# A change to a kernel

A Trainium2 kernel in raw Bass. Each change is traced through the code before it is run; then its result is given, and at the end why.

## The inputs

From the reference program:

~~~python
D_MODEL = 1024
BATCH = 1
SEQ = 256
DEPTH = 2
CHUNK = 64
PLE_DIM = 256
RMS_EPS = 1e-6
LRU_WIDTH = D_MODEL // 2
LRU_BLOCKS = 8
LRU_BLOCK = LRU_WIDTH // LRU_BLOCKS
CONV_WIDTH = 4
LRU_C = 8.0
ATT_HEADS = 8
ATT_HEAD_DIM = 64
ATT_WIDTH = ATT_HEADS * ATT_HEAD_DIM
IDX_HEADS = 8
IDX_DIM = 64
MAX_TOP_K = 256
Q_BLOCK = 128
N_BUCKETS = 32
MAX_DISTANCE = 128
EV_SPLIT = (LRU_WIDTH, LRU_WIDTH, ATT_WIDTH, ATT_WIDTH, ATT_WIDTH, IDX_HEADS * IDX_DIM, IDX_DIM, IDX_HEADS)
EV_IN = LRU_WIDTH * 2 + ATT_WIDTH * 3 + IDX_HEADS * IDX_DIM + IDX_DIM + IDX_HEADS
EV_OUT = LRU_WIDTH + ATT_WIDTH
RET_HEADS = 8
RET_QK_DIM = D_MODEL // RET_HEADS
RET_V_DIM = 2 * D_MODEL // RET_HEADS
RET_QK_WIDTH = RET_HEADS * RET_QK_DIM
RET_V_WIDTH = RET_HEADS * RET_V_DIM
OD_SPLIT = (RET_QK_WIDTH, RET_QK_WIDTH, RET_V_WIDTH, RET_V_WIDTH)
OD_IN = 2 * RET_QK_WIDTH + 2 * RET_V_WIDTH
ROPE_BASE = 10000.0
GN_EPS = 1e-5
N_GROUPS = 4
EXPERTS_PER_GROUP = 8
TOP_K_EXPERTS = 2
~~~

The reference program's inputs, by name, type and shape:

~~~text
x: float32 [1, 256, 1024]
p: float32 [2, 1, 256, 256]
rel_bias: float32 [32, 8]
mix_norm_g: float32 [2, 1024]
ffn_norm_g: float32 [2, 1024]
ple_norm_g: float32 [2, 1024]
ev_w_in: float32 [1, 1024, 3144]
ev_conv_w: float32 [1, 4, 512]
ev_conv_b: float32 [1, 512]
ev_lru_wa: float32 [1, 8, 64, 64]
ev_lru_ba: float32 [1, 512]
ev_lru_wx: float32 [1, 8, 64, 64]
ev_lru_bx: float32 [1, 512]
ev_lru_lambda: float32 [1, 512]
ev_q_norm_g: float32 [1, 64]
ev_k_norm_g: float32 [1, 64]
ev_w_out: float32 [1, 1024, 1024]
od_w_in: float32 [1, 1024, 6144]
od_gn_g: float32 [1, 2048]
od_w_out: float32 [1, 2048, 1024]
moe_w_group: float32 [2, 1024, 4]
moe_w_expert: float32 [2, 1024, 32]
moe_w_gate: float32 [2, 32, 1024, 512]
moe_w_up: float32 [2, 32, 1024, 512]
moe_w_down: float32 [2, 32, 512, 1024]
ple_w_up: float32 [2, 256, 1024]
ple_w_gate: float32 [2, 1024, 1024]
~~~

## The kernel

This version passes the check below. Parts that the changes do not touch are left out, as marked.

~~~python
from contextlib import ExitStack
import concourse.bass as bass
from concourse import mybir
ALU = mybir.AluOpType
ACT = mybir.ActivationFunctionType
F32 = mybir.dt.float32
I32 = mybir.dt.int32
AX = mybir.AxisListType.X
ds = bass.ds
P = 128
D = 1024
KD = D // P
S = 256
NT = S // P
BLK = 512
SLOT = KD * BLK
RING = 6
NSLOT = 10
DEPTH = 3
SPARE = RING
EARLY = 5
TAIL = NSLOT * SLOT + 2336
NH = 8
HD = 64
CH = 64
TOPK = 64
TOP = 2
NE = 32
NG = 4
EPG = NE // NG
FF = 512
KF = FF // P
PAIRS = 2 * S
TOK = 32
UNITS = S // TOK
QUARTERS = 4
QD = D // QUARTERS
VD = 256
EPS = 1e-6
GN_EPS = 1e-5
GELU_C = 0.7978845608028654
BANKS = 8
VECS = 82
KEPT = 4 * P + PAIRS + 2 * NE + EPG + NH + VECS
REL0 = S - 1
MASK = -1.0e30
TAKEN = -3.0e38
OUTSIDE = -1.0e38
class Loads:
    def __init__(self):
        even = [("iq", 0), ("q", 1), ("xa", 2), ("k", 3), ("ga", 4), ("v", 5), ("out0", 0), ("out1", 1)]
        odd = [("gate0_0", 7), ("gate0_1", 9), ("rq0", 0), ("rq1", 1), ("rk0", 2), ("rk1", 3), ("rv0", 4), ("rv1", 5),
               ("rv2", 0), ("rv3", 1), ("rg0", 2), ("rg1", 3), ("rg2", 4), ("rg3", 5)]
        odd += [(f"rout{c}", c) for c in range(4)]
        self.plain = [even, odd, [("gate1_0", 1), ("gate1_1", 2)]]
        self.at, self.turn, used = {}, {}, [0] * (NSLOT + 1)
        for name, slot in sum(self.plain, [("up0", NSLOT), ("up1", NSLOT)]):
            used[slot] += 1
            self.at[name], self.turn[name] = slot, used[slot]
GATE, UP, DOWN = range(3)
AHEAD = (GATE, DEPTH)
EXPERT_SLOTS = [[[2, 3, 4], [5, 9, 8], [0, 7, 1]], [[4, 5, 9], [8, 7, 0], [1, 2, 3]]]
def turns(l, j):
    return (NE - 1 - j) // DEPTH + 1 if l else 0
def own_turns(l, kind, j):
    return turns(l, j) - l * ((kind, j) == (GATE, 0))
ROTATED = ("rq0", "rq1", "rk0", "rk1")
GATE_LAG, BACK_LAG = 2, 4
HEAD_STEPS = NH + BACK_LAG
def pe_jobs():
    jobs = []
    xt = lambda w: [f"{w}_{c}" for c in range(4)]
    moe = lambda l: ([f"ffnT{l}_00", f"ffnT{l}_01", f"up{l}_00", f"up{l}_01", f"ffnT{l}_10", f"ffnT{l}_11", f"route{l}_0",
                      f"route{l}_1", f"up{l}_10", f"count{l}", f"up{l}_11"] + [f"acc{l}_{q}" for q in range(QUARTERS)])
    after = lambda l: ([f"hT{l}_{t}{c}" for t in range(2) for c in range(2)]
                       + [f"gate{l}_{t}{n}" for t in range(2) for n in range(2)])
    first_tile = ["mixT1_00", "mixT1_01"]
    jobs += xt("mixT0") + ["iq0", "iq1", "ikw", "bias"]
    jobs += ["q0", "q1"] + [f"dots{t}_{c}" for t in range(NT) for c in range(4)] + ["qn0", "qn1", "xa0", "xa1"]
    jobs += ["k0", "k1", "kn0", "kn1", "ga0", "ga1"] + [f"lru{m}" for m in range(4)]
    jobs += ["v0", "v1"] + [f"logit{t}_{c}" for t in range(NT) for c in range(4)]
    jobs += [f"out_{t}{n}" for t in range(2) for n in range(2)]
    jobs += ["probT00_0", "probT00_1", "probT10_0", "probT10_1", "probT11_0", "probT11_1", "pv0", "pv1", "gain0"]
    jobs += moe(0) + after(0) + first_tile
    jobs += ["rq0_0", "rq1_0", "mixT1_10", "mixT1_11", "rq0_1", "rq1_1"]
    for i, w in enumerate(ROTATED):
# ... lines 87 to 111 left out
    bank, turn, used = {}, {}, [0] * BANKS
# ... lines 113 to 123 left out
        bank[name], turn[name] = b, used[b]
    return bank, turn
def trunk(nc, x, ple_norm_g, ev_w_in, ev_w_out, od_w_in, od_w_out, moe_w_gate, moe_w_up, moe_w_down, ple_w_up,
          ple_w_gate, l_kept, l_bias, l_index, l_lru, l_route, l_p, c_rope, c_decay, out):
    loads = Loads()
    JOBS = pe_jobs()
    assert len(set(JOBS)) == len(JOBS)
    BANK, TURN = banks_of(JOBS)
    bias_scratch = nc.dram_tensor("bias_scratch", (NH, BLK), F32).ap()
    bias_copies = nc.dram_tensor("bias_copies", (P, NH * BLK), F32).ap()
    with ExitStack() as ctx:
        def sb(name, shape, dt=F32):
            return ctx.enter_context(nc.sbuf_tensor(name, shape, dt))
        def sem(name):
            return ctx.enter_context(nc.semaphore(name))
# ... lines 139 to 143 left out
        xT = sb("xT", [P, KD, S])
# ... lines 145 to 147 left out
        ident, before, ones, headmean = (cmain[:, i * P:(i + 1) * P] for i in range(4))
# ... lines 149 to 173 left out
        ps = ctx.enter_context(nc.psum_tensor("ps", [P, BANKS, 512], F32))
        def view(off, *dims, base=arena):
            n = 1
            for d in dims:
                n *= d
            assert base is not arena or off + n <= 18720, off + n
            v = base[:, off:off + n]
            names = "abcd"[:len(dims)]
            if len(dims) == 1:
                return v
            return v.rearrange(f"p ({' '.join(names)}) -> p {' '.join(names)}", **dict(zip(names, dims)))
        xT2 = xT[:, :, :].rearrange("p k s -> p (k s)")
        def held(i, k, cols):
            return big[:, i * SLOT:i * SLOT + k * cols].rearrange("p (k n) -> p k n", k=k)
        def slot(name, k, cols):
            return held(loads.at[name], k, cols)
        R = 0
# ... lines 191 to 230 left out
        apart = view(o, NT, TOK); o += 64
        share = view(o, NT, TOK); o += 64
        o = NSLOT * SLOT - RING * SLOT + BLK
        th = view(o, 2, P); o += 256
        hid = view(o, P // KF, KF); o += 128
        hidT = view(o, KF, TOK); o += 128
        shareT = view(o, S); o += 256
        yb = view(o, QD); o += 256
        landed = [sem(f"landed{i}") for i in range(NSLOT + 1)]
        weights_landed = [[sem(f"{w}_landed{j}") for w in ("gate", "up", "down")] for j in range(DEPTH)]
        spare_landed = sem("spare_landed")
        block_read = sem("block_read")
        bank_full = [sem(f"bank_full{i}") for i in range(BANKS)]
        bank_free = [sem(f"bank_free{i}") for i in range(BANKS)]
        h_loaded = [sem(f"h_loaded{t}") for t in range(NT)]
        const_loaded, table_loaded, pT_loaded = sem("const_loaded"), sem("table_loaded"), sem("pT_loaded")
        bias_stored, bias_copied, bias_loaded = sem("bias_stored"), sem("bias_copied"), sem("bias_loaded")
        ikw_loaded = sem("ikw_loaded")
# ... lines 249 to 270 left out
        h_ready = sem("h_ready")
# ... lines 272 to 290 left out
        def bank(name):
            return ps[:, BANK[name], :]
        def full(eng, name):
            eng.wait_ge(bank_full[BANK[name]], TURN[name])
        def emptied(name, ins):
            ins.then_inc(bank_free[BANK[name]], 1)
        def taken(eng, name):
            eng.wait_ge(bank_free[BANK[name]], TURN[name])
        def units(l, e):
            return UNITS * (NE * l + 1) + e * UNITS
        def pick_units(l, e):
            return UNITS * (NE + 1) * l + e * UNITS
        def done(l, e):
            return UNITS * NE * l + e * UNITS
        class Steps:
            def __init__(self, eng, sem):
                self.eng, self.sem, self.n = eng, sem, 0
            def __call__(self, ins):
                self.n += 1
                ins.then_inc(self.sem, 1)
            def sync(self):
                self.eng.wait_ge(self.sem, self.n)
        def bc(ap, axis, shape):
            return ap.unsqueeze(axis).to_broadcast(shape)
        even = ev_w_in[0].rearrange("(k p) n -> p k n", p=P)
        oddw = od_w_in[0].rearrange("(k p) n -> p k n", p=P)
        COL = {"xa": 0, "ga": 512, "q": 1024, "k": 1536, "v": 2048, "iq": 2560}
        eg = [moe_w_gate[l].rearrange("e (p k) n -> p e k n", p=P) for l in range(2)]
        eu = [moe_w_up[l].rearrange("e (p k) n -> p e k n", p=P) for l in range(2)]
        ed = [moe_w_down[l].rearrange("e (p k) n -> p e k n", p=P) for l in range(2)]
        RELEASE = {"iq": "iq1", "q": "q1", "xa": "xa1", "k": "k1", "ga": "ga1", "v": "v1", "out1": "out_11",
# ... lines 322 to 326 left out
        BLOCK_READ = {"out0": 1, "rout0": 2, "rout1": 3, "rout2": 4}
        block = ctx.enter_context(nc.Block())
        @block.sync
        def _(sync):
# ... lines 331 to 348 left out
            def read_by(name):
                if name in BLOCK_READ:
                    sync.wait_ge(block_read, BLOCK_READ[name])
                else:
                    full(sync, RELEASE[name])
            def expert_read(l, kind, e):
                sync.wait_ge(y_full if kind == DOWN else gu_full, units(l, e) + UNITS)
            def slot_free(i):
                if i in holder:
                    how, *what = holder[i]
                    how(*what)
            def plain(name):
                i = loads.at[name]
                slot_free(i)
                dst, src = source(name)
                sync.dma_start(dst, src).then_inc(landed[i], 16)
                holder[i] = read_by, name
            def expert(l, kind, e, j):
                w = (eg, eu, ed)[kind][l]
                dst = held(EXPERT_SLOTS[l][j][kind], *((KF, D) if kind == DOWN else (KD, BLK)))
                sync.dma_start(dst.unsqueeze(1), w[:, ds(e, 1), :, :]).then_inc(weights_landed[j][kind], 16)
            def arena_free(l):
                if l:
                    full(sync, "yT3_1")
                else:
                    taken(sync, "logit1_3")
            for t in range(NT):
                sync.dma_start(h[:, t, :], x[0, t * P:(t + 1) * P, :]).then_inc(h_loaded[t], 16)
# ... lines 377 to 391 left out
            for l in range(2):
                for name, _ in loads.plain[l][RING * (1 - l):]:
                    plain(name)
                for e in range(DEPTH):
                    for kind in range(3):
# ... lines 397 to 400 left out
                        if i < RING:
                            slot_free(i)
                        elif i == RING + 1 and l == 0:
                            full(sync, "pv1")
                        expert(l, kind, e, e)
                if l:
                    full(sync, "rout_11")
                else:
                    full(sync, "pv1")
                sync.dma_start(held(SPARE, KD, BLK), eg[l][:, AHEAD[1], :, :]).then_inc(spare_landed, 16)
                for e in range(DEPTH, DEPTH + 2):
                    for kind in range(3):
                        if (kind, e) != AHEAD:
                            expert_read(l, kind, e - DEPTH)
                            expert(l, kind, e, e % DEPTH)
                with sync.Fori(0, (NE - DEPTH - 2) // DEPTH) as it:
                    for j in range(DEPTH):
                        for kind in range(3):
                            e = it * DEPTH + 2 + j
                            expert_read(l, kind, e)
                            expert(l, kind, e + DEPTH, (2 + j) % DEPTH)
                for e in range(NE - DEPTH, NE):
                    for kind in range(3):
                        holder[EXPERT_SLOTS[l][e % DEPTH][kind]] = expert_read, l, kind, e
            for name, _ in loads.plain[2]:
                plain(name)
            for t in range(NT):
                sync.wait_ge(h_ready, 5 * NT + t + 1)
                sync.dma_start(out[0, t * P:(t + 1) * P, :], h[:, t, :]).then_inc(stored, 16)
            sync.wait_ge(stored, 16 * NT)
        @block.tensor
        def _(pe):
            next_job = [0]
            def begin(name):
                j = next_job[0]
                assert JOBS[j] == name, (JOBS[j], name)
                next_job[0] += 1
                if TURN[name] > 1:
                    pe.wait_ge(bank_free[BANK[name]], TURN[name] - 1)
                return bank(name)
            def end(name, ins):
                ins.then_inc(bank_full[BANK[name]], 1)
            def arrived(name):
                pe.wait_ge(landed[loads.at[name]], 16 * loads.turn[name])
                return name
            def transposes(name, sources, base=0):
                b = begin(name)
                for i, src in enumerate(sources):
                    ins = nc.tensor.transpose(b[:, i * P:(i + 1) * P], src, ident)
                end(name, ins)
            def features(names, w, rhs):
                for half, name in enumerate(names):
                    b = begin(name)
                    for i in range(2):
                        m = 2 * half + i
                        for k in range(KD):
                            ins = nc.tensor.matmul(b[:, i * S:(i + 1) * S], w[:, k, m * P:(m + 1) * P], rhs[:, k, :],
                                                   start=k == 0, stop=k == KD - 1)
                    end(name, ins)
            def tokens(names, w, first=0):
                for t, name in enumerate(names, first):
                    b = begin(name)
                    for k in range(KD):
                        ins = nc.tensor.matmul(b, xT[:, k, t * P:(t + 1) * P], w[:, k, :], start=k == 0,
                                               stop=k == KD - 1)
                    end(name, ins)
            def rows(name, lhs, blocks, kper, tiles=range(NT)):
                part = held_rows(name, tiles, kper)
                for i, blk in enumerate(blocks):
                    part(lhs, blk, i * kper, kper * len(blocks))
            def held_rows(name, tiles=range(NT), kper=4):
                banks = {}
                def part(lhs, blk, k0, kt):
                    w = slot(arrived(blk), kper, D)
                    for t in tiles:
                        for half in range(2):
                            job = f"{name}_{t}{half}"
                            if k0 == 0:
                                banks[job] = begin(job)
                            for kk in range(kper):
                                k = k0 + kk
                                ins = nc.tensor.matmul(banks[job], lhs(k, t), w[:, kk, half * 512:(half + 1) * 512],
                                                       start=k == 0, stop=k == kt - 1)
                            if k == kt - 1:
                                end(job, ins)
                    if blk in BLOCK_READ:
                        ins.then_inc(block_read, 1)
                return part
            def gain_rows(l):
                b = begin(f"gain{l}")
                pe.wait_ge(dgain_ready, l + 1)
                for q in range(QUARTERS):
                    ins = nc.tensor.matmul(b[TOK * q:TOK * q + TOK, 0:QD], ones[:, 0:TOK], dgain[:, 2 * q:2 * q + 2, :],
                                           start=True, stop=True)
                end(f"gain{l}", ins)
            def norm_transposes(name, count, src):
                for c in range(4):
                    if c == 0:
                        pe.wait_ge(*count)
                    transposes(f"{name}_{c}", [src[:, t, k * P:(k + 1) * P] for k in (2 * c, 2 * c + 1)
                                               for t in range(NT)])
# ... lines 502 to 532 left out
            def head_means(names, srcs):
                for i, (name, src) in enumerate(zip(names, srcs)):
                    b = begin(name)
                    taken(pe, src)
                    end(name, nc.tensor.matmul(b, headmean, sq[:, i, :], start=True, stop=True))
# ... lines 538 to 588 left out
            def moe(l):
                def embed(t, half, k):
                    name = f"up{l}_{t}{half}"
                    w = slot(f"up{l}", 2, D)
                    ins = nc.tensor.matmul(bank(name) if k else begin(name), pT[:, l, k, t * P:(t + 1) * P],
                                           w[:, k, half * 512:(half + 1) * 512], start=k == 0, stop=k == 1)
                    if k:
                        end(name, ins)
                def turn_rows(t):
                    pe.wait_ge(xn_ready, NT * (2 * l + 1) + t + 1)
                    for c in range(2):
                        transposes(f"ffnT{l}_{t}{c}", [xn_t[:, t, k * P:(k + 1) * P] for k in range(4 * c, 4 * c + 4)])
                def route(t):
                    for c in range(2):
                        taken(pe, f"ffnT{l}_{t}{c}")
                    b = begin(f"route{l}_{t}")
                    for k in range(KD):
                        ins = nc.tensor.matmul(b[:, 0:NG + NE], xT[:, k, t * P:(t + 1) * P], wroute[:, l, k, :],
                                               start=k == 0, stop=k == KD - 1)
                    end(f"route{l}_{t}", ins)
                def settled(b):
                    pe.wait_ge(bank_free[b], max(TURN[j] for j in JOBS[:next_job[0]] if BANK[j] == b))
                pe.wait_ge(route_loaded, 16)
                pe.wait_ge(pT_loaded, 16)
# ... lines 613 to 623 left out
                A = assign[:, 2].rearrange("p t g e -> p t (g e)")
# ... lines 625 to 629 left out
                end(f"count{l}", nc.tensor.matmul(b[:, 96:96 + NE], before, A[:, 1, :], start=False, stop=True))
                def gather(ready, by):
                    if ready is not None:
                        pe.wait_ge(pick_ready, ready)
                    for t in range(NT):
                        for q in range(QUARTERS):
                            ins = nc.tensor.matmul(ps[TOK * q:TOK * q + TOK, 4, 0:QD], pick[:, t, :],
                                                   xn_t[:, t, q * QD:(q + 1) * QD], start=t == 0, stop=t == NT - 1)
                    ins.then_inc(picked_full, by)
                def weights(kind, n, j, e=None):
                    if (kind, e) == AHEAD:
                        pe.wait_ge(spare_landed, 16 * (l + 1))
                        return held(SPARE, KD, BLK)
                    if (kind, j) == (GATE, 0) and e != 0:
                        n = n - 1
                    pe.wait_ge(weights_landed[j][kind], 16 * own_turns(l, kind, j) + 16 + n * 16)
                    return held(EXPERT_SLOTS[l][j][kind], *((KF, D) if kind == DOWN else (KD, BLK)))
                def gate_up(n, j, by, e=None):
                    w = [weights(kind, n, j, e).rearrange("p k (b h n) -> p k h b n", b=2, h=2) for kind in (GATE, UP)]
                    for k in range(KD):
                        for i in range(4):
                            ins = nc.tensor.matmul(ps[TOK * i:TOK * i + TOK, 5, 0:2 * P].rearrange("p (b n) -> p b n", b=2),
                                                   xe[:, k, :], w[i // 2][:, k, i % 2], start=k == 0, stop=k == KD - 1)
                    ins.then_inc(gu_full, by)
                def turn_share(by):
                    for t in range(NT):
                        for q in range(QUARTERS):
                            ins = nc.tensor.matmul(ps[TOK * q:TOK * q + TOK, 6, t * P:(t + 1) * P], share[:, t, :], ident,
                                                   start=True, stop=True)
                    ins.then_inc(share_full, by)
                def down(n, j, by):
                    wd = weights(DOWN, n, j)
                    for k in range(KF):
                        for q in range(QUARTERS):
                            ins = nc.tensor.matmul(ps[TOK * q:TOK * q + TOK, 7, 0:QD], hidT[:, k, :],
                                                   wd[:, k, q * QD:(q + 1) * QD], start=k == 0, stop=k == KF - 1)
                    ins.then_inc(y_full, by)
                def combine(by, first=False):
                    for t in range(NT):
                        for q in range(QUARTERS):
                            ins = nc.tensor.matmul(ps[:, q, t * QD:(t + 1) * QD], shareT[TOK * q:TOK * q + TOK, t * P:(t + 1) * P],
                                                   yb[TOK * q:TOK * q + TOK, :], start=first and t == 0, stop=True,
                                                   skip_group_check=True)
                    ins.then_inc(combined, by)
                def step(e, n, j, peeled=None):
                    u, p = units(l, e), pick_units(l, e)
                    pe.wait_ge(xe_ready, u + UNITS)
                    gate_up(n, j, UNITS, peeled)
                    gather(p + 2 * UNITS, UNITS)
                    pe.wait_ge(share_ready, done(l, e) + UNITS)
                    turn_share(UNITS)
                    pe.wait_ge(hidT_ready, u + UNITS)
                    down(n, j, UNITS)
                    pe.wait_ge(share_taken, u + UNITS)
                    pe.wait_ge(y_taken, u + UNITS)
                    combine(UNITS, peeled == 0)
                def chunks(e, n, j, peeled=None):
                    with pe.Fori(1, UNITS + 1) as c:
                        u = units(l, e)
                        gather(pick_units(l, e) + c, 1)
                        pe.wait_ge(xe_ready, u + c)
                        gate_up(n, j, 1, peeled)
                        pe.wait_ge(share_ready, done(l, e) + c)
                        turn_share(1)
                        pe.wait_ge(hidT_ready, u + c)
                        down(n, j, 1)
                        pe.wait_ge(share_taken, u + c)
                        pe.wait_ge(y_taken, u + c)
                        combine(1)
                def experts(one):
                    for e in range(EARLY):
                        one(e, e // DEPTH, e % DEPTH, e)
                    with pe.Fori(0, (NE - EARLY) // DEPTH) as it:
                        for j in range(DEPTH):
                            one(it * DEPTH + EARLY + j, it + (EARLY + j) // DEPTH, (EARLY + j) % DEPTH)
                def after():
                    for t in range(NT):
                        pe.wait_ge(h_ready, NT * (3 * l + 1) + t + 1)
                        for c in range(2):
                            transposes(f"hT{l}_{t}{c}", [h[:, t, k * P:(k + 1) * P] for k in range(4 * c, 4 * c + 4)])
                    for t in range(NT):
                        for c in range(2):
                            taken(pe, f"hT{l}_{t}{c}")
                        part = held_rows(f"gate{l}", (t,))
                        for i in range(2):
                            part(lambda k, t: xT[:, k, t * P:(t + 1) * P], f"gate{l}_{i}", 4 * i, 8)
                            if (l, t, i) == (0, 1, 0):
                                first_rows(0)
# ... lines 718 to 746 left out
            def first_rows(t):
                pe.wait_ge(xn_ready, NT * 2 + t + 1)
                for c in range(2):
                    transposes(f"mixT1_{t}{c}", [xn_t[:, t, k * P:(k + 1) * P] for k in range(4 * c, 4 * c + 4)])
# ... lines 751 to 758 left out
            def turn_rotated(i):
                for t in range(NT):
                    n = 2 * i + t
                    pe.wait_ge(rot_ready, n + 1)
                    transposes(f"{ROTATED[i]}T_{t}", [rotd[:, n % 2, j * P:(j + 1) * P] for j in range(4)])
# ... lines 764 to 778 left out
            def out_block(c):
                for t in range(NT):
                    taken(pe, f"yT{c}_{t}")
                routs(lambda k, t: yT[k // 4][:, k % 4, t * P:(t + 1) * P], f"rout{c}", 4 * c, 16)
# ... lines 783 to 813 left out
        def _(act):
            a = Steps(act, act_step)
            sc = nc.scalar
            def load(dst, src, s):
                act.dma_start(dst, src).then_inc(s, 16)
            load(kept[:, :], l_kept, const_loaded)
            load(view(R + 3072, NH + BLK)[0:NE, :], l_bias, table_loaded)
            def norm(i, ready, tiles=range(NT)):
                for t in tiles:
                    act.wait_ge(*ready(t))
                    sc.activation(xn[:, t * D:(t + 1) * D], h[:, t, :], ACT.Square,
                                  accum_out=nrm[:, t:t + 1]).then_inc(sumsq_ready, 1)
            def copy_out(name, dst, src, scale=1.0):
                full(act, name)
                emptied(name, sc.activation(dst, src, ACT.Copy, scale=scale))
            def gained(name, g, c):
                full(act, name)
                for i in range(2):
                    ins = sc.activation(xT[:, 2 * c + i, :], bank(name)[:, i * S:(i + 1) * S], ACT.Identity,
                                        scale=g[:, 2 * c + i:2 * c + i + 1])
                emptied(name, ins)
# ... lines 835 to 851 left out
            def raw_and_square(name, which, i):
                full(act, name)
                a(sc.activation(qkT[:, which, 2 * i:2 * i + 2, :].rearrange("p m s -> p (m s)"), bank(name), ACT.Copy))
                emptied(name, sc.activation(sq[:, i, :], bank(name), ACT.Square))
# ... lines 856 to 866 left out
            def roots(first):
                for i in range(2):
                    act.wait_ge(qms_ready, first + i + 1)
                    sc.activation(rsq[:, i, :], rsq[:, i, :], ACT.Sqrt).then_inc(qstd_ready, 1)
# ... lines 871 to 914 left out
            def mixed(t):
                name = f"mixT1_{t}1"
                full(act, name)
                for i in range(4):
                    ins = sc.activation(xT[:, 4 + i, t * P:(t + 1) * P], bank(name)[:, i * P:(i + 1) * P], ACT.Identity,
                                        scale=gmix[:, 1, 4 + i:5 + i])
                emptied(name, ins)
            def moe(l):
# ... lines 923 to 930 left out
                def embedded(t, half):
                    name = f"up{l}_{t}{half}"
                    full(act, name)
                    a(sc.activation(raw[:, t, half * 512:(half + 1) * 512], bank(name), ACT.Copy))
                    emptied(name, sc.activation(bank(name), bank(name), ACT.Square,
                                                accum_out=nrm[:, 4 + 2 * t + half:5 + 2 * t + half]))
# ... lines 937 to 942 left out
                act.wait_ge(info_ready, l + 1)
                def tanh(value, by):
                    act.wait_ge(gu_full, value)
                    sc.activation(th[0:2 * TOK].rearrange("p b n -> p (b n)"), ps[0:2 * TOK, 5, 0:2 * P], ACT.Tanh,
                                  scale=0.5).then_inc(tanh_done, by)
                def take_share(value, by):
                    act.wait_ge(share_full, value)
                    sc.activation(shareT, ps[:, 6, 0:S], ACT.Copy).then_inc(share_taken, by)
                def take_y(value, by):
                    act.wait_ge(y_full, value)
                    sc.activation(yb, ps[:, 7, 0:QD], ACT.Copy).then_inc(y_taken, by)
                count = act.value_load(most[0:1, l:l + 1], min_val=0, max_val=S)
                with act.If(count < TOK + 1):
                    with act.Fori(0, NE) as e:
                        for take in (tanh, take_share, take_y):
                            take(units(l, e) + UNITS, UNITS)
                with act.Else():
                    with act.Fori(0, NE) as e:
                        with act.Fori(1, UNITS + 1) as c:
                            for take in (tanh, take_share, take_y):
                                take(units(l, e) + c, 1)
                for t in range(NT):
                    copy_out(f"hT{l}_{t}1", xT[:, 4:8, t * P:(t + 1) * P], bank(f"hT{l}_{t}1").rearrange(
                        "p (m s) -> p m s", m=4))
                for n in range(4):
                    name = f"gate{l}_{n // 2}{n % 2}"
                    if n >= 2:
                        act.wait_ge(sig_used, 4 * l + n - 1)
                    full(act, name)
                    emptied(name, sc.activation(sig[:, n % 2, :], bank(name), ACT.Tanh, scale=0.5))
                    if n == 1 and l == 0:
                        norm(2, lambda t: (h_ready, NT * 2 + t + 1), (0,))
                        mixed(0)
            moe(0)
            norm(2, lambda t: (h_ready, NT * 2 + t + 1), (1,))
            mixed(1)
            def turned_out(j):
                i, c = divmod(j, 2)
                for t in range(NT):
                    name = f"{ROTATED[j]}T_{t}"
                    copy_out(name, rkT[:, i, 4 * c:4 * c + 4, t * P:(t + 1) * P],
                             bank(name).rearrange("p (h s) -> p h s", h=4))
# ... lines 985 to 999 left out
        def _(dve):
            v = Steps(dve, dve_step)
            ve = nc.vector
            def normalise(i, t):
                dve.wait_ge(sumsq_ready, NT * i + t + 1)
                ve.tensor_scalar(nrm[:, 2 + t:3 + t], nrm[:, t:t + 1], 1.0 / D, EPS, ALU.mult,
                                 ALU.add).then_inc(ms_ready, 1)
                dve.wait_ge(rstd_ready, NT * i + t + 1)
                ve.tensor_scalar(xn[:, t * D:(t + 1) * D], h[:, t, :], nrm[:, 2 + t:3 + t], None,
                                 ALU.mult).then_inc(xn_ready, 1)
            def gained(name, g, c):
                full(dve, name)
                for i in range(2):
                    ins = ve.tensor_scalar(xT[:, 2 * c + i, :], bank(name)[:, i * S:(i + 1) * S],
                                           g[:, 2 * c + i:2 * c + i + 1], None, ALU.mult)
                    if i == 0:
                        v(ins)
                emptied(name, ins)
            def add_rows(name, norm=None):
                for t in range(NT):
                    for half in range(2):
                        job = f"{name}_{t}{half}"
                        hh = h[:, t, half * 512:(half + 1) * 512]
                        full(dve, job)
                        emptied(job, ve.tensor_tensor(hh, hh, bank(job), ALU.add))
                        taken(dve, job)
                    dve.sem_inc(h_ready, 1)
                    if t == 0 and norm is not None:
                        normalise(norm, 0)
# ... lines 1029 to 1157 left out
            for t in range(NT):
# ... lines 1159 to 1172 left out
                v.sync()
                ve.tensor_scalar(soft[:, 0, t, :], soft[:, 0, t, :], -1.0, None, ALU.mult).then_inc(max_ready, 1)
            for t in range(NT):
                keys = (t + 1) * P
# ... lines 1177 to 1181 left out
            def gain_diagonals(l):
                ve.tensor_tensor(dgain, bc(ident, 1, [P, KD, P]), bc(gffn[:, l, :], 2, [P, KD, P]),
                                 ALU.mult).then_inc(dgain_ready, 1)
                full(dve, f"gain{l}")
                emptied(f"gain{l}", ve.transpose(gT, bank(f"gain{l}")[:, 0:QD].rearrange("p (m k) -> p k m", k=KD)))
            gain_diagonals(0)
            add_rows("out", 1)
            def mixed(t):
                name = f"mixT1_{t}0"
                full(dve, name)
                emptied(name, ve.tensor_tensor(xT[:, 0:4, t * P:(t + 1) * P], bank(name).rearrange("p (m s) -> p m s", m=4),
                                               bc(gmix[:, 1, 0:4], 2, [P, 4, P]), ALU.mult))
            def moe(l):
                def turned(t):
                    name = f"ffnT{l}_{t}0"
                    full(dve, name)
                    emptied(name, ve.tensor_tensor(xT[:, 0:4, t * P:(t + 1) * P],
                                                   bank(name).rearrange("p (m s) -> p m s", m=4),
                                                   bc(gffn[:, l, 0:4], 2, [P, 4, P]), ALU.mult))
# ... lines 1201 to 1235 left out
                v.sync()
                ve.tensor_scalar(chosen, rest, TAKEN, None, ALU.is_equal).then_inc(assign_ready, 1)
                v(ve.tensor_tensor(ex[:, :, 0:NG], grp, bc(best, 2, [P, NT, NG]), ALU.subtract))
                v(ve.tensor_tensor(ex[:, :, NG:NG + 1], top[:, :, 1:2], top[:, :, 0:1], ALU.subtract))
# ... lines 1240 to 1254 left out
                def weighed():
# ... lines 1256 to 1268 left out
                    ins.then_inc(wgt_ready, 1)
                def turn_picked(value, pick_value, turn, by):
                    dve.wait_ge(picked_full, pick_value)
                    ve.transpose(xe, ps[:, 4, 0:QD].rearrange("p (m k) -> p k m", k=KD)).then_inc(xturn_done, by)
                    dve.wait_ge(xturn_done, turn)
                    ve.tensor_tensor(xe, xe, gT, ALU.mult).then_inc(xe_ready, by)
                def hidden(value, by):
                    t2, u2 = th[0:2 * TOK].rearrange("p b n -> p (b n)"), ps[0:2 * TOK, 5, 0:2 * P]
                    dve.wait_ge(tanh_done, value)
                    ve.scalar_tensor_tensor(out=t2, in0=t2, scalar=1.0, in1=u2, op0=ALU.add,
                                            op1=ALU.mult).then_inc(gated_done, by)
                    dve.wait_ge(gated_done, value)
                    for b in range(2):
                        ins = ve.scalar_tensor_tensor(
                            out=hid[2 * TOK * b:2 * TOK * b + 2 * TOK].rearrange("p m k -> p (m k)"), in0=th[0:2 * TOK, b, :],
                            scalar=0.5, in1=ps[2 * TOK:P, 5, b * P:(b + 1) * P], op0=ALU.mult, op1=ALU.mult)
                    ins.then_inc(hid_done, by)
                    dve.wait_ge(hid_done, value)
                    ve.transpose(hidT, hid.rearrange("p m k -> p k m")).then_inc(hidT_ready, by)
                def turn_narrow(e):
                    turn_picked(units(l, e) + UNITS, pick_units(l, e) + UNITS, done(l, e) + UNITS, UNITS)
                def hidden_narrow(e):
                    hidden(units(l, e) + UNITS, UNITS)
# ... lines 1292 to 1318 left out
                with dve.Else():
# ... lines 1320 to 1325 left out
                    scaled()
                    with dve.Fori(EARLY, NE) as e:
                        with dve.Fori(1, UNITS + 1) as c:
                            turn_picked(units(l, e) + c, pick_units(l, e) + UNITS + c, done(l, e) + c, 1)
                            hidden(units(l, e) + c, 1)
                for t in range(NT):
                    hq = h[:, t, :].rearrange("p (q n) -> p q n", q=QUARTERS)
                    dve.wait_ge(combined, UNITS * NE * (l + 1))
                    ve.tensor_tensor(hq, hq, ps[:, 0:QUARTERS, t * QD:(t + 1) * QD], ALU.add).then_inc(h_ready, 1)
                dve.wait_ge(h_ready, NT * (3 * l + 2))
                for q in range(QUARTERS):
                    dve.sem_inc(bank_free[BANK[f"acc{l}_{q}"]], 1)
                for t in range(NT):
                    full(dve, f"hT{l}_{t}0")
                    emptied(f"hT{l}_{t}0", ve.tensor_copy(xT[:, 0:4, t * P:(t + 1) * P],
                                                          bank(f"hT{l}_{t}0").rearrange("p (m s) -> p m s", m=4)))
                for n in range(4):
                    t, half = divmod(n, 2)
                    cols = slice(half * 512, (half + 1) * 512)
                    taken(dve, f"gate{l}_{t}{half}")
                    ve.scalar_tensor_tensor(out=sigp[:, n % 2, :], in0=sig[:, n % 2, :], scalar=1.0,
                                            in1=ple[:, t, cols], op0=ALU.add, op1=ALU.mult).then_inc(sig_used, 1)
# ... lines 1348 to 1377 left out
            def odd_back(c, t):
                name = f"yT{c}_{t}"
                full(dve, name)
                emptied(name, ve.tensor_tensor(yT[c][:, :, t * P:(t + 1) * P],
                                               bank(name).rearrange("p (k s) -> p k s", k=4),
                                               bc(ggn[:, 4 * c:4 * c + 4], 2, [P, 4, P]), ALU.mult))
# ... lines 1384 to 1434 left out
        def _(pool):
# ... lines 1436 to 1440 left out
            def root(i):
                for t in range(NT):
                    pool.wait_ge(ms_ready, NT * i + t + 1)
                    po.tensor_tensor(nrm[:, 2 + t:3 + t], nrm[:, 2 + t:3 + t], neghalf[:, 0:1],
                                     ALU.pow).then_inc(rstd_ready, 1)
# ... lines 1446 to 1452 left out
            def moe(l):
                root(2 * l + 1)
                def pick_rows(e, columns, turn, by):
                    po.tensor_tensor(apart, bc(columns, 1, [P, NT, TOK]),
                                     rk[:, 0, :, ds(e, 1)].to_broadcast([P, NT, TOK]),
                                     ALU.subtract).then_inc(apart_ready, by)
                    pool.wait_ge(apart_ready, turn)
                    pool.sem_inc(pick_begun, 1)
                    po.tensor_scalar(pick, apart, 0.0, None, ALU.is_equal).then_inc(pick_ready, by)
                def weigh(e, turn, by):
                    pool.wait_ge(pick_ready, turn)
                    pool.sem_inc(weigh_begun, 1)
                    po.tensor_tensor(share, pick, rk[:, 1, :, ds(e, 1)].to_broadcast([P, NT, TOK]), ALU.mult).then_inc(share_ready, by)
                def rstd():
                    pool.wait_ge(gu_full, units(l, DEPTH) + UNITS)
                    pool.dma_start(pleg, ple_norm_g[l:l + 1, :].to_broadcast([P, D])).then_inc(pleg_loaded, 16)
                    pool.wait_ge(ple_ms_ready, l + 1)
                    po.tensor_tensor(nrm[:, 2:4], nrm[:, 2:4], neghalf[:, 0:2], ALU.pow).then_inc(ple_rstd_ready, 1)
# ... lines 1471 to 1477 left out
                    def picked_and_weighed(e):
                        pool.wait_ge(picked_full, pick_units(l, e))
                        pick_rows(e, iota[:, 1:1 + TOK], done(l, e) + UNITS, UNITS)
                        pool.wait_ge(share_full, units(l, e))
                        weigh(e, pick_units(l, e) + UNITS, UNITS)
# ... lines 1483 to 1489 left out
                    def picked_and_weighed(e, c):
                        pool.wait_ge(picked_full, pick_units(l, e) + UNITS + c - 1)
                        pick_rows(e, iota[:, ds(c * TOK - (TOK - 1), TOK)], done(l, e) + c, 1)
                        pool.wait_ge(share_full, units(l, e) + c - 1)
                        weigh(e, pick_units(l, e) + c, 1)
# ... lines 1495 to 1504 left out
            root(2)
            pool.wait_ge(h_ready, NT * 3)
            pool.dma_start(decay, c_decay).then_inc(odd_loaded, 16)
            pool.dma_start(rope, c_rope).then_inc(odd_loaded, 16)
# ... lines 1509 to 1519 left out
_INS = ["x", "ple_norm_g", "ev_w_in", "ev_w_out", "od_w_in", "od_w_out", "moe_w_gate", "moe_w_up", "moe_w_down",
# ... lines 1521 to 1576 left out
def kernel(**inputs):
    import concourse.bacc as _bacc
    from concourse.bass_utils import run_bass_kernel_spmd as _run
    nc = _bacc.Bacc("TRN2", target_bir_lowering=False, num_devices=1)
    arrays, args = {}, []
    for name, a in _laid_out(inputs).items():
        arrays[f"in_{name}_dram"] = a
        args.append(nc.dram_tensor(f"in_{name}_dram", a.shape, mybir.dt.from_np(a.dtype), kind="ExternalInput").ap())
    args.append(nc.dram_tensor("out_dram", (1, S, D), F32, kind="ExternalOutput").ap())
    trunk(nc, *args)
    r = _run(nc, [arrays], core_ids=[0])
    return r.results[0]["out_dram"]
~~~

## The check

Each version is built for the chip and then run in the instruction-level simulator with its race detector on. The run must end, and the outputs must be finite and agree with the reference within bounds. A version can fail by a data race, a semaphore race, a deadlock, NaN or inf, wrong values, a read of memory that it has not written, or a refusal by the build. The simulator fills memory that was never written with NaN and refuses most reads of bytes that still belong to an earlier tile.

## Change 1, to the kernel above

~~~diff
--- before.py
+++ after.py
@@ -18,7 +18,7 @@
 NSLOT = 10
 DEPTH = 3
 SPARE = RING
-EARLY = 5
+EARLY = 4
 TAIL = NSLOT * SLOT + 2336
 NH = 8
 HD = 64
@@ -26,6 +26,7 @@
 TOPK = 64
 TOP = 2
 NE = 32
+LAST = NE - 1
 NG = 4
 EPG = NE // NG
 FF = 512
@@ -60,10 +61,11 @@
 GATE, UP, DOWN = range(3)
 AHEAD = (GATE, DEPTH)
 EXPERT_SLOTS = [[[2, 3, 4], [5, 9, 8], [0, 7, 1]], [[4, 5, 9], [8, 7, 0], [1, 2, 3]]]
-def turns(l, j):
-    return (NE - 1 - j) // DEPTH + 1 if l else 0
-def own_turns(l, kind, j):
-    return turns(l, j) - l * ((kind, j) == (GATE, 0))
+def ring_turn(kind, e):
+    return e % DEPTH if kind != GATE or e < DEPTH else (e - 1) % DEPTH
+def earlier(l, kind, j):
+    apart = DEPTH if kind == GATE else LAST
+    return l * sum(ring_turn(kind, e) == j for e in range(NE) if e != apart)
 ROTATED = ("rq0", "rq1", "rk0", "rk1")
 GATE_LAG, BACK_LAG = 2, 4
 HEAD_STEPS = NH + BACK_LAG
@@ -72,8 +74,7 @@
     xt = lambda w: [f"{w}_{c}" for c in range(4)]
     moe = lambda l: ([f"ffnT{l}_00", f"ffnT{l}_01", f"up{l}_00", f"up{l}_01", f"ffnT{l}_10", f"ffnT{l}_11", f"route{l}_0",
                       f"route{l}_1", f"up{l}_10", f"count{l}", f"up{l}_11"] + [f"acc{l}_{q}" for q in range(QUARTERS)])
-    after = lambda l: ([f"hT{l}_{t}{c}" for t in range(2) for c in range(2)]
-                       + [f"gate{l}_{t}{n}" for t in range(2) for n in range(2)])
+    after = lambda l: [f"{w}{l}_{t}{i}" for t in range(2) for w in ("hT", "gate") for i in range(2)]
     first_tile = ["mixT1_00", "mixT1_01"]
     jobs += xt("mixT0") + ["iq0", "iq1", "ikw", "bias"]
     jobs += ["q0", "q1"] + [f"dots{t}_{c}" for t in range(NT) for c in range(4)] + ["qn0", "qn1", "xa0", "xa1"]
@@ -239,6 +240,7 @@
         landed = [sem(f"landed{i}") for i in range(NSLOT + 1)]
         weights_landed = [[sem(f"{w}_landed{j}") for w in ("gate", "up", "down")] for j in range(DEPTH)]
         spare_landed = sem("spare_landed")
+        half_landed = [[sem(f"{w}_half_landed{i}") for i in range(2)] for w in ("up", "down")]
         block_read = sem("block_read")
         bank_full = [sem(f"bank_full{i}") for i in range(BANKS)]
         bank_free = [sem(f"bank_free{i}") for i in range(BANKS)]
@@ -367,6 +369,12 @@
                 w = (eg, eu, ed)[kind][l]
                 dst = held(EXPERT_SLOTS[l][j][kind], *((KF, D) if kind == DOWN else (KD, BLK)))
                 sync.dma_start(dst.unsqueeze(1), w[:, ds(e, 1), :, :]).then_inc(weights_landed[j][kind], 16)
+            def last_halves(l, kind):
+                k = (KF if kind == DOWN else KD) // 2
+                dst = held(EXPERT_SLOTS[l][LAST % DEPTH][kind], *((KF, D) if kind == DOWN else (KD, BLK)))
+                for i in range(2):
+                    sync.dma_start(dst[:, i * k:(i + 1) * k, :], (eg, eu, ed)[kind][l][:, LAST, i * k:(i + 1) * k, :]).then_inc(
+                        half_landed[kind - 1][i], 16)
             def arena_free(l):
                 if l:
                     full(sync, "yT3_1")
@@ -408,20 +416,24 @@
                 else:
                     full(sync, "pv1")
                 sync.dma_start(held(SPARE, KD, BLK), eg[l][:, AHEAD[1], :, :]).then_inc(spare_landed, 16)
-                for e in range(DEPTH, DEPTH + 2):
-                    for kind in range(3):
-                        if (kind, e) != AHEAD:
-                            expert_read(l, kind, e - DEPTH)
-                            expert(l, kind, e, e % DEPTH)
-                with sync.Fori(0, (NE - DEPTH - 2) // DEPTH) as it:
+                for kind in (UP, DOWN):
+                    expert_read(l, kind, 0)
+                    expert(l, kind, DEPTH, 0)
+                expert(l, GATE, EARLY, ring_turn(GATE, EARLY))
+                with sync.Fori(0, (LAST - EARLY) // DEPTH) as it:
                     for j in range(DEPTH):
-                        for kind in range(3):
-                            e = it * DEPTH + 2 + j
-                            expert_read(l, kind, e)
-                            expert(l, kind, e + DEPTH, (2 + j) % DEPTH)
+                        e = it * DEPTH + EARLY + j
+                        for kind in (UP, DOWN):
+                            expert_read(l, kind, it * DEPTH + EARLY - DEPTH + j)
+                            expert(l, kind, e, (EARLY + j) % DEPTH)
+                        expert_read(l, GATE, it * DEPTH + EARLY - DEPTH + 1 + j)
+                        expert(l, GATE, it * DEPTH + EARLY + 1 + j, (EARLY + j) % DEPTH)
+                for kind in (UP, DOWN):
+                    expert_read(l, kind, LAST - DEPTH)
+                    last_halves(l, kind)
                 for e in range(NE - DEPTH, NE):
                     for kind in range(3):
-                        holder[EXPERT_SLOTS[l][e % DEPTH][kind]] = expert_read, l, kind, e
+                        holder[EXPERT_SLOTS[l][ring_turn(kind, e)][kind]] = expert_read, l, kind, e
             for name, _ in loads.plain[2]:
                 plain(name)
             for t in range(NT):
@@ -640,13 +652,20 @@
                     if (kind, e) == AHEAD:
                         pe.wait_ge(spare_landed, 16 * (l + 1))
                         return held(SPARE, KD, BLK)
-                    if (kind, j) == (GATE, 0) and e != 0:
-                        n = n - 1
-                    pe.wait_ge(weights_landed[j][kind], 16 * own_turns(l, kind, j) + 16 + n * 16)
+                    if kind == GATE and e is None:
+                        j = (j - 1) % DEPTH
+                    elif e is not None:
+                        n = n if kind != GATE or e < DEPTH else (e - 1) // DEPTH
+                        j = ring_turn(kind, e)
+                    if kind == GATE or e != LAST:
+                        pe.wait_ge(weights_landed[j][kind], 16 * earlier(l, kind, j) + 16 + n * 16)
                     return held(EXPERT_SLOTS[l][j][kind], *((KF, D) if kind == DOWN else (KD, BLK)))
-                def gate_up(n, j, by, e=None):
-                    w = [weights(kind, n, j, e).rearrange("p k (b h n) -> p k h b n", b=2, h=2) for kind in (GATE, UP)]
+                def gate_up(nn, j, by, e=None):
+                    w = [weights(kind, n, j, e).rearrange("p k (b h n) -> p k h b n", b=2, h=2)
+                         for kind, n in ((GATE, nn[0]), (UP, nn[1]))]
                     for k in range(KD):
+                        if e == LAST and k % (KD // 2) == 0:
+                            pe.wait_ge(half_landed[0][k // (KD // 2)], 16 * (l + 1))
                         for i in range(4):
                             ins = nc.tensor.matmul(ps[TOK * i:TOK * i + TOK, 5, 0:2 * P].rearrange("p (b n) -> p b n", b=2),
                                                    xe[:, k, :], w[i // 2][:, k, i % 2], start=k == 0, stop=k == KD - 1)
@@ -657,9 +676,11 @@
                             ins = nc.tensor.matmul(ps[TOK * q:TOK * q + TOK, 6, t * P:(t + 1) * P], share[:, t, :], ident,
                                                    start=True, stop=True)
                     ins.then_inc(share_full, by)
-                def down(n, j, by):
-                    wd = weights(DOWN, n, j)
+                def down(nn, j, by, peeled=None):
+                    wd = weights(DOWN, nn[1], j, peeled)
                     for k in range(KF):
+                        if peeled == LAST and k % (KF // 2) == 0:
+                            pe.wait_ge(half_landed[1][k // (KF // 2)], 16 * (l + 1))
                         for q in range(QUARTERS):
                             ins = nc.tensor.matmul(ps[TOK * q:TOK * q + TOK, 7, 0:QD], hidT[:, k, :],
                                                    wd[:, k, q * QD:(q + 1) * QD], start=k == 0, stop=k == KF - 1)
@@ -679,7 +700,7 @@
                     pe.wait_ge(share_ready, done(l, e) + UNITS)
                     turn_share(UNITS)
                     pe.wait_ge(hidT_ready, u + UNITS)
-                    down(n, j, UNITS)
+                    down(n, j, UNITS, peeled)
                     pe.wait_ge(share_taken, u + UNITS)
                     pe.wait_ge(y_taken, u + UNITS)
                     combine(UNITS, peeled == 0)
@@ -692,22 +713,23 @@
                         pe.wait_ge(share_ready, done(l, e) + c)
                         turn_share(1)
                         pe.wait_ge(hidT_ready, u + c)
-                        down(n, j, 1)
+                        down(n, j, 1, peeled)
                         pe.wait_ge(share_taken, u + c)
                         pe.wait_ge(y_taken, u + c)
                         combine(1)
                 def experts(one):
                     for e in range(EARLY):
-                        one(e, e // DEPTH, e % DEPTH, e)
-                    with pe.Fori(0, (NE - EARLY) // DEPTH) as it:
+                        one(e, (e // DEPTH, e // DEPTH), e % DEPTH, e)
+                    with pe.Fori(0, (LAST - EARLY) // DEPTH) as it:
                         for j in range(DEPTH):
-                            one(it * DEPTH + EARLY + j, it + (EARLY + j) // DEPTH, (EARLY + j) % DEPTH)
+                            one(it * DEPTH + EARLY + j, (it + (EARLY - 1 + j) // DEPTH, it + (EARLY + j) // DEPTH),
+                                (EARLY + j) % DEPTH)
+                    one(LAST, (LAST // DEPTH, LAST // DEPTH), LAST % DEPTH, LAST)
                 def after():
                     for t in range(NT):
                         pe.wait_ge(h_ready, NT * (3 * l + 1) + t + 1)
                         for c in range(2):
                             transposes(f"hT{l}_{t}{c}", [h[:, t, k * P:(k + 1) * P] for k in range(4 * c, 4 * c + 4)])
-                    for t in range(NT):
                         for c in range(2):
                             taken(pe, f"hT{l}_{t}{c}")
                         part = held_rows(f"gate{l}", (t,))
@@ -961,10 +983,11 @@
                         with act.Fori(1, UNITS + 1) as c:
                             for take in (tanh, take_share, take_y):
                                 take(units(l, e) + c, 1)
-                for t in range(NT):
-                    copy_out(f"hT{l}_{t}1", xT[:, 4:8, t * P:(t + 1) * P], bank(f"hT{l}_{t}1").rearrange(
-                        "p (m s) -> p m s", m=4))
                 for n in range(4):
+                    if n % 2 == 0:
+                        t = n // 2
+                        copy_out(f"hT{l}_{t}1", xT[:, 4:8, t * P:(t + 1) * P], bank(f"hT{l}_{t}1").rearrange(
+                            "p (m s) -> p m s", m=4))
                     name = f"gate{l}_{n // 2}{n % 2}"
                     if n >= 2:
                         act.wait_ge(sig_used, 4 * l + n - 1)
@@ -1332,10 +1355,10 @@
                     hq = h[:, t, :].rearrange("p (q n) -> p q n", q=QUARTERS)
                     dve.wait_ge(combined, UNITS * NE * (l + 1))
                     ve.tensor_tensor(hq, hq, ps[:, 0:QUARTERS, t * QD:(t + 1) * QD], ALU.add).then_inc(h_ready, 1)
-                dve.wait_ge(h_ready, NT * (3 * l + 2))
-                for q in range(QUARTERS):
-                    dve.sem_inc(bank_free[BANK[f"acc{l}_{q}"]], 1)
-                for t in range(NT):
+                    if t == 1:
+                        dve.wait_ge(h_ready, NT * (3 * l + 2))
+                        for q in range(QUARTERS):
+                            dve.sem_inc(bank_free[BANK[f"acc{l}_{q}"]], 1)
                     full(dve, f"hT{l}_{t}0")
                     emptied(f"hT{l}_{t}0", ve.tensor_copy(xT[:, 0:4, t * P:(t + 1) * P],
                                                           bank(f"hT{l}_{t}0").rearrange("p (m s) -> p m s", m=4)))
~~~

### Trace

1. Hunks in order.
 - `EARLY` goes from 5 to 4, and `LAST` = 31 is added.
 - `turns`/`own_turns` become `ring_turn`/`earlier`: slot indices and landed counts of the expert weights.
 - `after(l)` in `pe_jobs` is reordered, changing job order and perhaps banks for `hT` and `gate`.
 - New semaphores `half_landed[2][2]`.
 - New `last_halves` on sync: two DMAs per kind into the last expert's up and down slots.
 - The sync expert loop now moves gates one slot earlier; `holder` follows it.
 - PE `weights`, `gate_up`, `down`, `step`, `chunks`, `experts`: new counts, plus half waits for expert 31.
 - PE `after()`: two token-tile loops are merged into one.
 - ACT `moe`: the `hT{l}_{t}1` copies move into the `n` loop.
 - DVE: the `acc` bank releases and `hT{l}_{t}0` copies join the `h` add loop.

2. Gate ring on sync. Gates 0, 1, 2 go to turns 0, 1, 2, and gate 3 goes to `SPARE`. `expert(l, GATE, EARLY, ring_turn(GATE, EARLY))` puts gate 4 in turn 3 % 3 = 0. It follows `expert_read(l, kind, 0)`, whose UP form waits on `gu_full` for expert 0, the old reader. The `Fori` has (31 - 4) // 3 = 9 trips.
 - Trip 0, j=0: up/down 4 into turn 1 after expert 1; gate 5 into turn 1 after expert 2, while the old holder is gate 1.
 - Trip 0, j=2: gate 7 into turn 0 after expert 4, the old holder exactly.
 - Trip 4, j=1: up/down 17 into turn 2 after 14; gate 18 into turn 2 after 15, the old holder of that gate slot.
 - Trip 8, j=2: up/down 30 into turn 0 after 27; gate 31 into turn 0 after 28, whose gate had turn 27 % 3 = 0.

 The overwrites are all ordered by `expert_read`.

3. Last halves. `expert_read(l, kind, LAST - DEPTH)` waits for expert 28, the holder of turn 1. UP has k=4, so each destination is `dst[:, 4i:4i+4, :]`, shape [128, 4, 512]; the source `[:, 31, 4i:4i+4, :]` has the same shape. DOWN has k=2, [128, 2, 1024] both ways. Each half has its own semaphore, as the Trainium skill's DMA page advises for transfers in flight, and the PE waits for 16·(l+1). These are full counts. The `holder` entries are gates 29, 30, 31 in turns 1, 2, 0 and up/down in 2, 0, 1, matching the loads.

4. PE counts. In the peel, expert 3 UP has n=1, j=0, so it waits for 32 after loads 0 and 3. In loop trip 0, e=4: gate j=(1-1)%3=0 with n=0+3//3=1, so 32 after gates 0 and 4; UP j=1, n=1, so 32 after 1 and 4. For e=6 gate turn is 2 and n=5//3=1, after gates 2 and 6. In trip 4, e=17 has gate n=4+4//3=5 in turn 1: gates 1, 5, 8, 11, 14, 17 are six loads, 96 = 16+80. For expert 31, gate n=30//3=10 asks 176, and turn 0 got 0, 4, 7, …, 31: eleven loads. `earlier(1, GATE, 0)` counts the same eleven. `earlier(1, UP, 1)` counts 1, 4, …, 28, ten, leaving out 31, which used the half semaphore. UP and DOWN of 31 skip the ordinary wait, but `gate_up` waits at k=0 and k=4 and `down` at k=0 and k=2. No stale weight read remains.

5. Does the DVE move hold the PE up at `hT{l}_00`? For t=0 the DVE adds `h[:, 0]`, increments `h_ready`, then does `full(dve, f"hT{l}_{t}0")`; the four `acc` banks are released only at t=1. Were `hT{l}_00` in one of banks 0 to 3, `begin` would wait for a release behind that very wait. The bank comes from `banks_of`, partly left out, so this stays undecided. The other side is sound: any later job in an `acc` bank waits for `bank_free`, which follows `dve.wait_ge(h_ready, NT * (3 * l + 2))`, so the t=1 add has read the banks.

6. Layer 0 on ACT, after the experts. The order is now:
 - n=0: `copy_out("hT0_01")`, then `full` of `gate0_00` and its tanh.
 - n=1: `gate0_01`, then, since `n == 1 and l == 0`, `norm(2, …, (0,))` and `mixed(0)`.
 - n=2: `copy_out("hT0_11")`, then `gate0_10`.

 `norm` waits for `h_ready` = 5, the first tile after the gate stage. `mixed(0)` does `full(act, "mixT1_01")`.

7. Does anything produce `mixT1_01` without ACT having reached n=2? Its producer is PE `first_rows(0)`, which transposes into `mixT1_00` and `mixT1_01`. The sole printed call sits at `if (l, t, i) == (0, 1, 0)`, after `part` with i=0 in the t=1 pass. The merged PE loop now runs, for t=1:
 - wait `h_ready` ≥ 4;
 - transposes `hT0_10`, `hT0_11`;
 - `taken(pe, "hT0_10")`, `taken(pe, "hT0_11")`;
 - gate part 0 (`gate0_10`, `gate0_11`);
 - `first_rows(0)`.

 `taken` waits for `bank_free[BANK[name]]` ≥ `TURN[name]`. For `hT0_10` the DVE releases it in its own loop. For `hT0_11` the release is `emptied` inside ACT's `copy_out`, now at n=2.

8. Closing the circle: ACT at n=1 waits for `mixT1_01`; the PE must pass `taken(pe, "hT0_11")` before issuing that transpose; the release of `hT0_11` is an ACT instruction behind ACT's wait. Could another increment lift the count? The DVE empties only `hT0_t0`, and later jobs on that bank follow on the PE, which is stopped. The job orders agree too: `hT0_11` precedes `mixT1_00` in `after(0) + first_tile`. The former ACT code copied both tiles ahead of the `n` loop, and that removal takes away the release the PE needs. The wait is circular on every schedule, whatever banks are chosen. Even if `norm` or the DVE stalls earlier, the run does not pass this point.

9. Remaining places. Layer 1 skips the `mixed(0)` branch: ACT n=2 copies `hT1_11` first, and `sig_used` waits for n=2 come after that. DVE gets `hT1_10` after the PE's gate tile 0, which needs only ACT n=0. No cycle shows there apart from the bank of step 5. `EARLY` also sets the DVE peel, whose body is partly left out; the printed `Fori(EARLY, NE)` covers the rest.

10. Weighing: the weight ring, counts and half loads agree through both layers, so no race or stale read is expected ahead of the first layer's tail. The bank question in step 5 is possible and would also be a hang. The ACT/PE cycle at `mixT1_01` and `hT0_11` is certain from the printed lines. The forecast is a deadlock in the tail of layer 0's expert stage.

Verdict before the run: it deadlocks (chance of passing: 3 in 100).

### Result

The version deadlocked.

~~~text
DeadlockException: Deadlock detected!
simulate(): machine quiescent with 16 timeline(s) still parked — deadlock:
  core 0 I-1606: parked on SemWait { wait: SyncWait { sync_type: semaphore, id: 141, ant_name: Some("bank_free7"), wait_mode: sem_ge_imm, wait_value: Some(9), wait_reg: None }, receive_overhead_ns: 12 }
  core 0 I-193: parked on SemWait { wait: SyncWait { sync_type: semaphore, id: 126, ant_name: Some("bank_full0"), wait_mode: sem_ge_imm, wait_value: Some(13), wait_reg: None }, receive_overhead_ns: 0 }
  core 0 I-5002: parked on SemWait { wait: SyncWait { sync_type: semaphore, id: 127, ant_name: Some("bank_full1"), wait_mode: sem_ge_imm, wait_value: Some(12), wait_reg: None }, receive_overhead_ns: 8 }
  core 0 I-5754: parked on SemWait { wait: SyncWait { sync_type: semaphore, id: 126, ant_name: Some("bank_full0"), wait_mode: sem_ge_imm, wait_value: Some(12), wait_reg: None }, receive_overhead_ns: 7 }
[cut]
~~~

## Trying a fix

Steps 7 and 8 found this fault. `bank_free7` at 9 fits the PE's `taken(pe, "hT0_11")`; `bank_full1` at 12 fits ACT's wait for `mixT1_01`, though the banks are likely only, since `banks_of` is partly left out and the message is cut. ACT must copy `hT0_11` before `mixed(0)`.

~~~diff
--- before.py
+++ after.py
@@ -984,9 +984,9 @@
                             for take in (tanh, take_share, take_y):
                                 take(units(l, e) + c, 1)
+                def copy_upper(t):
+                    copy_out(f"hT{l}_{t}1", xT[:, 4:8, t * P:(t + 1) * P], bank(f"hT{l}_{t}1").rearrange(
+                        "p (m s) -> p m s", m=4))
+                copy_upper(0)
                 for n in range(4):
-                    if n % 2 == 0:
-                        t = n // 2
-                        copy_out(f"hT{l}_{t}1", xT[:, 4:8, t * P:(t + 1) * P], bank(f"hT{l}_{t}1").rearrange(
-                            "p (m s) -> p m s", m=4))
                     name = f"gate{l}_{n // 2}{n % 2}"
                     if n >= 2:
@@ -994,4 +994,6 @@
                     full(act, name)
                     emptied(name, sc.activation(sig[:, n % 2, :], bank(name), ACT.Tanh, scale=0.5))
+                    if n == 1:
+                        copy_upper(1)
                     if n == 1 and l == 0:
                         norm(2, lambda t: (h_ready, NT * 2 + t + 1), (0,))
~~~

ACT now empties `gate0_01`, then `hT0_11`, and only then enters `norm` and `mixed(0)`. That follows the PE's order, so `first_rows(0)` can be reached, and the merged loops stay. The release counts do not change. In layer 1 the copy still stands between gates 1 and 2. The remaining risk is a second fault in layer 1's half loads or in left-out peel code; the printed counts agree, so a pass is likely. Chance of passing: 88 in 100.

The patched version passed the check.

The patched version passed, which confirms that copying `hT0_11` before `mixed(0)` ends the deadlock; it was not run on a chip. The patch cures the fault and keeps the interleaved loops. ACT's `norm` for the first tile stands behind the PE's `hT0_11` transposes, as it did before change 1. Matching banks 7 and 1 to jobs rests on left-out lines. No other hunk was tested alone.

## Why change 1 failed

The deciding rule is from the code: a wait is never met when the increment it needs comes from another engine that is itself held by a release standing later in the waiting engine's own stream.

Before change 1, a separate ACT loop copied both tiles ahead of the `n` loop, so the release of `hT0_11` stood before `mixed(0)`.

A chip would hang too (not run): the Trainium skill, "Debugging Trainium Hangs", lists unsatisfiable semaphore waits as a cause, and ACT's queue is strict FIFO.

The trace in hindsight. The forecast was right. Steps 6 to 8 decided it, and they hold. The counts recounted also hold, among them 176 for gate 31, 96 for gate 17, ten for `earlier(1, UP, 1)`, `h_ready` 4 and 5.

Step 5 rested on left-out `banks_of` lines and stayed open. The patched version keeps that DVE order and ends, so in that simulator run it is no hang. Step 9's doubt about the partly unprinted DVE peel is settled the same way. The weight ring and half loads of steps 2 to 4 also stand in the patched version.

To carry over. When an engine's releases are moved later in its stream, check for each moved release whether any wait now ahead of it on that engine depends, directly or through other engines, on that release, including branches taken at only one iteration or layer.
